# A change to a kernel

A Trainium2 kernel in Tile. Each change is traced through the code before it is run; then its result is given, and at the end why.

## The inputs

From the reference program:

~~~python
D_MODEL = 1024
BATCH = 1
SEQ = 1024
DEPTH = 1
CHUNK = 64
SUB = 16
N_SUB = CHUNK // SUB
EPS = 1e-6
A_HEADS = 8
A_DK = 128
A_KEY = A_HEADS * A_DK
A_DV = D_MODEL // A_HEADS
B_HEADS = 4
B_KEY = D_MODEL // 2
B_DK = B_KEY // B_HEADS
B_DV = D_MODEL // B_HEADS
B_RANK = 16
B_GATE_NORM = 16.0
C_HEADS = 8
C_DK = 128
C_KEY = C_HEADS * C_DK
C_DV = D_MODEL // C_HEADS
C_CONV = 4
C_QKV = 2 * C_KEY + D_MODEL
D_FF = 4 * D_MODEL
N_BRANCH = 3
SPLITS = (A_KEY, A_KEY, D_MODEL, D_MODEL,
          B_KEY, B_KEY, D_MODEL, B_RANK, D_MODEL,
          C_QKV, C_HEADS, C_HEADS, D_MODEL,
          N_BRANCH * D_MODEL)
N_IN = 2 * A_KEY + 2 * D_MODEL + 2 * B_KEY + 2 * D_MODEL + B_RANK + C_QKV + 2 * C_HEADS + D_MODEL + N_BRANCH * D_MODEL
kernel_name = 'hybrid_hgrn2_gla_gdn_encoder'
_first_inputs = setup_inputs
_narrow_inputs = setup_inputs
~~~

The reference program's inputs, by name, type and shape:

~~~text
x: float32 [1, 1024, 1024]
ln_mix_pre: float32 [1, 1024]
ln_mix_post: float32 [1, 1024]
ln_mlp_pre: float32 [1, 1024]
ln_mlp_post: float32 [1, 1024]
w_in: float32 [1, 1024, 14368]
hgrn_lb_logits: float32 [1, 1024]
gla_w_gk: float32 [1, 16, 512]
gla_b_gk: float32 [1, 512]
gdn_conv: float32 [1, 4, 3072]
gdn_a_log: float32 [1, 8]
gdn_dt_bias: float32 [1, 8]
hgrn_onorm: float32 [1, 128]
gla_onorm: float32 [1, 256]
gdn_onorm: float32 [1, 128]
w_out: float32 [1, 1024, 1024]
w_up: float32 [1, 1024, 4096]
w_down: float32 [1, 4096, 1024]
~~~

## The kernel

This version passes the check below. Parts that the changes do not touch are left out, as marked.

~~~python
from contextlib import ExitStack
import numpy as np
import concourse.bass as bass
import concourse.tile as tile
from concourse import mybir
from concourse._compat import with_exitstack
F32 = mybir.dt.float32
F32R = mybir.dt.float32r
I32 = mybir.dt.int32
AF = mybir.ActivationFunctionType
ALU = mybir.AluOpType
AX = mybir.AxisListType
PSUM = bass.MemoryType.PSUM
DRAM = bass.MemoryType.DRAM
P = 128
T = 1024
D = 1024
NK = 8
EPS = 1e-6
DK = 128
SLOT = 528
BIG = 1040
NEG = -1e30
LEVELS = (0, 1, 2, 4, 8, 16)
WTILES, UTILES, UIN, BIN, DEPTH, PLAIN = 26, 10, 5, 4, 5, 3
OFF = {}
# ... lines 27 to 32 left out
def _cols(name, start, n):
    return (OFF[name] + start, n)
# ... lines 35 to 51 left out
def layout(inputs):
    f = {k: np.asarray(v) for k, v in inputs.items()}
    w, up = f["w_in"][0], f["w_up"][0]
    def tiled(m):
        k, n = m.shape
        return np.ascontiguousarray(m.reshape(k // P, P, n).transpose(1, 0, 2))
    def take(segs):
        return tiled(np.concatenate([w[:, s:s + n] for s, n in segs], axis=1))
    def percol(v):
        return np.ascontiguousarray(v.reshape(-1, P).T)
    def rows(v):
        return np.ascontiguousarray(np.broadcast_to(v.reshape(1, -1), (P, v.size)))
    i = np.arange(P)
    masks = np.zeros((P, 6, 64), np.float32)
    masks[:, 0] = i[:, None] == 2 * np.arange(64)[None]
    masks[:, 1] = i[:, None] // 2 == np.arange(64)[None]
    for n, h in enumerate(LEVELS[2:]):
        blk = np.arange(64)[None] // h
        masks[:, 2 + n] = (i[:, None] // (2 * h) == blk) & (i[:, None] % (2 * h) < h)
    consts = np.zeros((P, 5, P), np.float32)
    consts[:, 4, :64] = i[:, None] % 64 == np.arange(64)[None]
# ... lines 73 to 76 left out
    return {
# ... lines 78 to 92 left out
        "dtb": rows(f["gdn_dt_bias"][0]),
        "masks": masks,
        "consts": consts,
    }
class Pipe:
    def __init__(self, ctx, tc, a, out):
        self.tc, self.nc, self.a, self.out = tc, tc.nc, a, out
        pool = lambda name, bufs=1, **k: ctx.enter_context(tc.tile_pool(name=name, bufs=bufs, **k))
        self.const = pool("const")
        self.hold = ExitStack()
        ctx.enter_context(tc.tile_pool(name="edge", bufs=1, side="right")).tile([P, 8], F32, name="edge")
        self.hp = self.hold.enter_context(tc.tile_pool(name="h", bufs=1, side="right"))
        self.dram = pool("scratch", space=DRAM)
        self.psum = ctx.enter_context(ExitStack())
        self.banks = ExitStack()
        self.pj = self.banks.enter_context(tc.tile_pool(name="pj", bufs=5, space=PSUM))
        self.mx = self.banks.enter_context(tc.tile_pool(name="mx", bufs=3, space=PSUM))
# ... lines 110 to 112 left out
    def name(self, s):
        self.n += 1
        return f"{s}_{self.n}"
    def scratch(self, s, shape):
        return self.dram.tile(list(shape), F32, name=self.name(s))
    def bank(self, s="mx"):
        return self.mx.tile([P, 512], F32, name=self.name(s), tag="mx")
    def pbank(self):
        return self.pj.tile([P, 512], F32, name=self.name("pj"), tag="pj")
    def m(self, s):
        return self.mp.tile([P, SLOT], F32, name=self.name(s), tag="m")
    def c(self, s):
        return self.cp.tile([P, 512], F32, name=self.name(s), tag="c")
    def e(self, s):
        return self.ep.tile([P, 512], F32, name=self.name(s), tag="e")
    def big(self, s, dt=F32, n=1024):
        return self.wp.tile([P, BIG], dt, name=self.name(s), tag="w")[:, :n]
    def w4(self, s, dt=F32):
        return self.big(s, dt)
    def tiny(self, s, n):
        return self.tp.tile([P, 64], F32, name=self.name(s), tag="tiny")[:, :n]
    def split(self, raw, hi, lo):
        return self.nc.scalar.copy(hi, raw), self.nc.vector.tensor_tensor(lo, raw, hi, ALU.subtract)
    def load_w(self, src, nk, width, late=None):
        with self.tc.high_priority(offset=self.ahead):
            return self._load_w(src, nk, width, late)
    def _load_w(self, src, nk, width, late):
        per = 1024 // width
        out = []
        for c in range(0, nk, per):
# ... lines 143 to 146 left out
            hi, lo = (pool.tile([P, BIG], F32R, name=self.name(n), tag="w")[:, :m * width] for n in ("whi", "wlo"))
# ... lines 148 to 151 left out
    def product(self, bank, stat, mov, close=True, opened=False, more=False):
        n = len(stat)
        def mm(x, y, first, last):
            self.nc.tensor.matmul(bank, x, y, start=first and not (opened or more), stop=last and close, skip_group_check=more)
        for k in range(n):
            (sh, sl), (mh, ml) = stat[k], mov[k]
            mm(sh, mh, k == 0, False)
            mm(sh, ml, False, False)
            mm(sl, mh, False, k == n - 1)
    def rsqrt(self, x, n):
        v = self.nc.vector
        y, t = self.tiny("rs_y", n), self.tiny("rs_t", n)
        v.tensor_scalar(y.bitcast(I32), x.bitcast(I32), 1, None, ALU.logical_shift_right)
        v.tensor_scalar(y.bitcast(I32), y.bitcast(I32), -1.0, float(0x5F3759DF), ALU.mult, ALU.add)
        v.tensor_scalar(x, x, -0.5, None, ALU.mult)
        for i in range(3):
            v.tensor_tensor(t, y, y, ALU.mult)
            v.tensor_tensor(t, t, x, ALU.mult)
            v.scalar_tensor_tensor(x if i == 2 else y, t, 1.5, y, ALU.add, ALU.mult)
    def soon(self):
        return self.tc.high_priority(offset=self.evac)
    def rstd(self, ms, eps):
        v = self.nc.vector
        y, t, h = self.tiny("rq_y", 1), self.tiny("rq_t", 1), self.tiny("rq_h", 1)
        self.nc.scalar.activation(y, ms, AF.Sqrt, bias=eps)
        v.tensor_scalar(h, ms, eps, -0.5, ALU.add, ALU.mult)
        v.reciprocal(y, y)
        v.tensor_tensor(t, y, y, ALU.mult)
        v.tensor_tensor(t, t, h, ALU.mult)
        v.scalar_tensor_tensor(h, t, 1.5, y, ALU.add, ALU.mult)
        return h
def load_consts(p):
    nc, c, a = p.nc, p.const, p.a
    cs = c.tile([P, 5, P], F32, name="cs")
    nc.sync.dma_start(cs, a["consts"])
    p.ident, p.tri, p.neg, p.ones = (cs[:, i, :] for i in range(4))
    p.fold = cs[:, 4, 0:64]
    p.lnpre = c.tile([P, 8], F32, name="lnpre")
    nc.sync.dma_start(p.lnpre, a["lnpre"])
def load_more(p):
    nc, c, a = p.nc, p.const, p.a
    mk = c.tile([P, 6, 64], F32, name="mk")
    nc.sync.dma_start(mk, a["masks"])
    p.masks = mk.bitcast(I32)
    for n, w in (("onorm", 512), ("lbl", 8), ("bgk", 4), ("alog", 8), ("dtb", 8)):
        t = c.tile([P, w], F32, name=n)
        nc.sync.dma_start(t, a[n])
        setattr(p, n, t)
    p.conv = c.tile([P, 24, 4], F32, name="conv")
    nc.sync.dma_start(p.conv, a["conv"])
    nc.vector.tensor_scalar(p.onorm, p.onorm, 0.5, None, ALU.mult)
def lower_bound(p):
    nc, v = p.nc, p.nc.vector
    mx, e, lb, om = (p.const.tile([P, 8], F32, name=n) for n in ("lb_mx", "lb_e", "lb", "lb_om"))
    v.tensor_copy(mx, p.lbl)
    v.tensor_tensor(e, p.lbl, mx, ALU.subtract)
    nc.scalar.activation(e, e, AF.Exp)
    v.reciprocal(mx, e)
    v.tensor_tensor(e, e, mx, ALU.mult)
    v.tensor_tensor(lb, e, e, ALU.subtract)
    v.tensor_scalar(lb, lb, 0.0, 1.0, ALU.max, ALU.min)
    v.tensor_scalar(om, lb, -1.0, 1.0, ALU.mult, ALU.add)
    p.lb, p.om = lb, om
def stage_in(p):
    nc, v = p.nc, p.nc.vector
    hi = p.hp.tile([P, NK, T], F32R, name="hT_hi", tag="hi")
    lo = p.hp.tile([P, NK, T], F32R, name="hT_lo", tag="lo")
    p.h = (hi, lo)
    def front(t):
        xs = []
        for j in range(2):
            xt = p.stage.tile([P, D], F32, name=p.name("x_in"), tag="x_in", bufs=4)
# ... lines 224 to 229 left out
        for xt in xs:
            junk, ms = p.stage.tile([P, D], F32, name=p.name("junk"), tag="junk"), p.tiny("ms_x", 1)
# ... lines 232 to 235 left out
    def back(t, xs):
        dst = slice(t * P, (t + 2) * P)
        for k0 in range(0, NK, 2):
            b = p.bank("xT")
            for i in range(2):
                for j in range(2):
                    o = (2 * i + j) * P
                    nc.tensor.transpose(b[:, o:o + P], xs[j][:, (k0 + i) * P:(k0 + i + 1) * P], p.ident)
            for i in range(2):
                k, s = k0 + i, b[:, 2 * i * P:2 * (i + 1) * P]
                nc.scalar.activation(hi[:, k, dst], s, AF.Identity, scale=p.lnpre[:, k:k + 1])
                v.scalar_tensor_tensor(lo[:, k, dst], s, p.lnpre[:, k:k + 1], hi[:, k, dst], ALU.mult, ALU.subtract)
    xs = front(0)
    yield
# ... lines 250 to 254 left out
def h_moving(p, half):
    s = slice(half * 512, half * 512 + 512)
    return [(p.h[0][:, k, s], p.h[1][:, k, s]) for k in range(NK)]
def h_stationary(p, t):
    s = slice(t * P, (t + 1) * P)
    return [(p.h[0][:, k, s], p.h[1][:, k, s]) for k in range(NK)]
def channel(w, j):
    return [(hi[:, j * P:(j + 1) * P], lo[:, j * P:(j + 1) * P]) for hi, lo in w]
def bc(ap, shape):
    return ap.broadcast_to(list(shape))
def small_part(p):
    nc, v, act = p.nc, p.nc.vector, p.nc.scalar
    wgk = p.m("wgk")[0:16, :512]
    nc.sync.dma_start(wgk, p.a["wgk"])
    sm = []
    for half in range(2):
        b = p.bank("smT")
        for c in range(4):
            nc.tensor.transpose(b[0:16, c * P:(c + 1) * P], p.narrow[:, half * 4 + c, 0:16], p.ident)
        s = p.m("sm")[0:16, :512]
        act.copy(s, b[0:16, :])
        sm.append(s)
    cab = p.narrow[:, :, 16:32].rearrange("p c (s h) -> p c s h", s=2)
    p.beta = p.const.tile([P, 64], F32, name="beta")
    act.activation(p.beta.rearrange("p (h c) -> p h c", h=8), cab[:, :, 1, :].rearrange("p c h -> p h c"), AF.Sigmoid)
    fb = []
    def decay_exp(heads):
        for hd in heads:
            for half in range(2):
                b = p.bank("fb")
                nc.tensor.matmul(b, wgk[:, hd * P:(hd + 1) * P], sm[half], start=True, stop=True)
                x, t = p.e("fbx"), p.m("fbt")[:, :512]
                act.activation(x, b, AF.Identity, bias=p.bgk[:, hd:hd + 1])
                act.activation(t, x, AF.Abs)
                act.activation(t, t, AF.Exp, scale=-1.0)
                fb.append((hd, half, x, t))
    def decay_log():
        for _, _, x, t in fb:
            act.activation(t, t, AF.Ln, bias=1.0)
            v.scalar_tensor_tensor(x, x, 0.0, t, ALU.min, ALU.subtract)
    def decay_end():
        for hd, half, x, t in fb:
            act.activation(x, x, AF.Exp, scale=1.0 / 16.0)
            p.fbd[hd, half] = p.scratch("fb", [P, 512])
            nc.scalar.dma_start(p.fbd[hd, half], x)
        fb.clear()
    p.dtd, p.fbd = {}, {}
    la = p.tiny("la", 64)
    u, t1 = p.tiny("sp_u", 64), p.tiny("sp_t", 64)
    ea = p.tiny("ea", 8)
    act.activation(ea, p.alog, AF.Exp)
    u3 = u.rearrange("p (h c) -> p h c", h=8)
    v.tensor_tensor(u3, cab[:, :, 0, :].rearrange("p c h -> p h c"), bc(p.dtb.unsqueeze(2), [P, 8, 8]), ALU.add)
    act.activation(t1, u, AF.Abs)
    act.activation(t1, t1, AF.Exp, scale=-1.0)
    decay_exp(range(4))
    act.activation(t1, t1, AF.Ln, bias=1.0)
    v.scalar_tensor_tensor(u, u, 0.0, t1, ALU.max, ALU.add)
    v.tensor_scalar(ea, ea, -1.0, None, ALU.mult)
    v.tensor_tensor(la.rearrange("p (h c) -> p h c", h=8), u3, bc(ea.unsqueeze(2), [P, 8, 8]), ALU.mult)
    decay_log()
    b = p.bank("cum")
    nc.tensor.matmul(b[:, 0:64], p.tri, la, start=True, stop=True)
    nc.tensor.matmul(b[:, 64:128], p.ones, la, start=True, stop=True)
    nc.tensor.matmul(b[0:64, 128:256], la, p.tri, start=True, stop=True)
    keep = lambda n, s=64: p.const.tile([P, s], F32, name=n)
    p.bcol, p.alast, p.ebcol, p.ekd = keep("bcol"), keep("alast"), keep("ebcol"), keep("ekd")
    v.tensor_copy(p.bcol, b[:, 0:64])
    v.tensor_tensor(p.ekd, b[:, 64:128], p.bcol, ALU.subtract)
    act.activation(p.ekd, p.ekd, AF.Exp)
    act.activation(p.alast, b[:, 64:128], AF.Exp)
    act.activation(p.ebcol, p.bcol, AF.Exp)
    br = p.m("brow")
    v.tensor_copy(br[0:64, 0:128], b[0:64, 128:256])
    act.activation(br[0:64, 128:256], br[0:64, 0:128], AF.Exp)
    p.brow, p.ebrow = p.scratch("brow", [64, P]), p.scratch("ebrow", [64, P])
    nc.sync.dma_start(p.brow, br[0:64, 0:128])
    nc.sync.dma_start(p.ebrow, br[0:64, 128:256])
    decay_end()
    yield
    for h in range(8):
        for half in range(2):
            bb = p.e("browb").rearrange("p (c i) -> p c i", c=4)
            r0 = h * 8 + half * 4
            nc.sync.dma_start(bb, p.brow[r0:r0 + 4, :].partition_broadcast(P))
            for c in range(4):
                v.scalar_tensor_tensor(bb[:, c, :], bb[:, c, :], p.bcol[:, r0 + c:r0 + c + 1], p.neg,
                                       ALU.subtract, ALU.add)
            act.activation(bb, bb, AF.Exp)
            d = p.scratch("dt", [P, 4, P])
            nc.scalar.dma_start(d, bb)
            p.dtd[h, half] = d
        if h % 2:
            yield
def conv_silu(p, project, ct, s):
    nc, v, act = p.nc, p.nc.vector, p.nc.scalar
    pad, acc = p.big("pad", n=BIG), p.big(s)
    v.memset(pad[:, 0:3], 0.0)
    for half in range(2):
        b, t = project(half), slice(half * 512, half * 512 + 512)
        with p.soon():
            act.copy(pad[:, 3 + half * 512:515 + half * 512], b)
            act.activation(acc[:, t], b, AF.Identity, scale=p.conv[:, ct, 3:4])
    for j in range(3):
        v.scalar_tensor_tensor(acc, pad[:, j:j + T], p.conv[:, ct, j:j + 1], acc, ALU.mult, ALU.add)
    act.activation(acc, acc, AF.Silu)
    return acc
def projected(p, w):
    def run(half):
        b = p.pbank()
        p.product(b, w, h_moving(p, half))
        return b
    return run
def keys_part(p, w, pair):
    nc, v = p.nc, p.nc.vector
    for j in range(2):
        h = 2 * pair + j
        full = conv_silu(p, projected(p, channel(w, j)), 8 + h, "ks")
        for half in range(2):
            ks = full[:, half * 512:half * 512 + 512]
            d = p.scratch("ks", [P, 512])
            nc.scalar.dma_start(d, ks)
            p.ksd[h, half] = d
            kb = p.bank("kk")
            for c in range(4):
                kc = ks[:, c * P:(c + 1) * P]
                nc.tensor.matmul(kb[:, c * P:(c + 1) * P], kc, kc, start=True, stop=True)
            dt = p.m("dt_in")[:, :512]
            nc.sync.dma_start(dt.rearrange("p (c i) -> p c i", c=4), p.dtd[h, half])
            nt = p.m("nt")[:, :512]
            v.tensor_tensor(nt, kb, dt, ALU.mult)
            n4 = nt.rearrange("p (c s i) -> p c s i", c=4, s=2)
            for a in range(2):
                r0 = a * 64 + h * 8 + half * 4
                nc.sync.dma_start(p.dgd[r0:r0 + 4].rearrange("c j i -> j c i"), n4[a * 64:a * 64 + 64, :, a, :])
            p.ntd[h, half] = p.scratch("nt", [64, 4, 64])
            nc.sync.dma_start(p.ntd[h, half], n4[0:64, :, 1, :])
def solve_part(p):
    nc, v = p.nc, p.nc.vector
    keep = lambda n, s=64: p.const.tile([P, s], F32, name=n)
    def turn(x, dst):
        w = p.m("turn")[:, :P]
        v.memset(w, 0.0)
        for a in (0, 64):
            v.tensor_copy(w[a:a + 64, a:a + 64], x[a:a + 64, :])
        b = p.bank("turn")
        nc.tensor.matmul(b[:, 0:64], w, p.fold, start=True, stop=True)
        v.tensor_copy(dst, b[:, 0:64])
    p.early.close()
    yp = p.early.enter_context(p.tc.tile_pool(name="solve", bufs=1, reuse_waits="tile"))
    sv = yp.tile([P, 64, 64], F32, name="sv", tag="y16")
    for i in range(4):
        nc.sync.dma_start(sv[:, 16 * i:16 * i + 16, :], p.dgd[:, 16 * i:16 * i + 16, :])
    diag = sv.rearrange("p j i -> p (j i)")[:, 0:4096:65]
    rows, brows = p.tiny("rows", 64), p.tiny("brows", 64)
    turn(p.beta, brows)
    v.tensor_scalar(rows, diag, EPS, None, ALU.add)
    p.rsqrt(rows, 64)
    v.scalar_tensor_tensor(brows, brows, -1.0, rows, ALU.mult, ALU.mult)
    turn(rows, p.rk)
    p.nrb, p.skbe, p.skd = keep("nrb"), keep("skbe"), keep("skd")
    v.scalar_tensor_tensor(p.nrb, p.rk, -1.0, p.beta, ALU.mult, ALU.mult)
    v.tensor_tensor(p.skbe, p.nrb, p.ebcol, ALU.mult)
    v.tensor_tensor(p.skd, p.rk, p.ekd, ALU.mult)
    yield
    v.tensor_tensor(sv, sv, bc(brows.unsqueeze(1), [P, 64, 64]), ALU.mult)
    yield
    v.tensor_tensor(sv, sv, bc(rows.unsqueeze(2), [P, 64, 64]), ALU.mult)
    v.memset(diag, 1.0)
    yield
    for j in range(1, 63):
        n = 63 - j
        lim = 512 // n
        for c0 in range(0, j, lim):
            m = min(lim, j - c0)
            t3 = yp.tile([P, 512], F32, name=p.name("sv_t"), tag="sv_t", bufs=2)[:, :m * n].rearrange("p (c i) -> p c i", c=m)
            v.tensor_tensor(t3, bc(sv[:, j, j + 1:64].unsqueeze(1), [P, m, n]),
                            bc(sv[:, c0:c0 + m, j:j + 1], [P, m, n]), ALU.mult)
            v.tensor_tensor(sv[:, c0:c0 + m, j + 1:64], sv[:, c0:c0 + m, j + 1:64], t3, ALU.add)
        yield
    p.zsd = p.scratch("zs", [P, 64, 64])
    nc.sync.dma_start(p.zsd, sv)
    p.xsd = p.scratch("xs", [64, 64, 64])
    for i0 in range(0, 64, 8):
        xt = p.m("xt")[0:64, :512].rearrange("p (i j) -> p i j", i=8)
        v.tensor_copy(xt, sv[0:64].rearrange("p j i -> p i j")[:, i0:i0 + 8, :])
        nc.sync.dma_start(p.xsd[:, i0:i0 + 8, :], xt)
    yield
def blocks(t, h):
    return t.rearrange("p (n two h) -> p n two h", two=2, h=h)
def linear_attention(p, q, qx, k, f, v_at, dv, o_out, ss_out):
    nc, v, act, mm = p.nc, p.nc.vector, p.nc.scalar, p.nc.tensor.matmul
    at = p.big("at")
    st = None
    nc.gpsimd.memset(at, 0.0)
    at3 = at.rearrange("p (c i) -> p c i", c=8)
    k3 = k.rearrange("p (c i) -> p c i", c=8)
    q3 = q.rearrange("p (c i) -> p c i", c=8)
    def put(lev, h, data, c=slice(0, 8)):
        dst = at.rearrange("p (c n two h) -> p c n two h", c=8, two=2, h=h)
        dst = dst[:, c, :, 0 if lev == 0 else 1, :]
        n = 64 // h
        mask = bc(p.masks[:, lev, :].rearrange("p (n h) -> p n h", h=h).unsqueeze(1), [P, c.stop - c.start, n, h])
        v.copy_predicated(dst, mask, data.rearrange("p c (n h) -> p c n h", h=h))
    def update(h):
        fb, qb, kb = blocks(f, h), blocks(q, h), blocks(k, h)
        n = 512 // h
        first, second = fb[:, :, 0, h - 1:h], fb[:, :, 1, h - 1:h]
        v.tensor_tensor(qb[:, :, 1, :], qb[:, :, 1, :], bc(first, [P, n, h]), ALU.mult)
        v.tensor_tensor(kb[:, :, 0, :], kb[:, :, 0, :], bc(second, [P, n, h]), ALU.mult)
        v.tensor_tensor(second, second, first, ALU.mult)
    b = p.bank("E").rearrange("p (c i) -> p c i", c=8)
    for c in range(8):
        mm(b[:, c, 0:64], k3[:, c, :], q3[:, c, 0:128:2], start=True, stop=True)
    put(0, 1, b[:, :, 0:64])
    f2, q2, k2 = blocks(f, 1), blocks(q, 1), blocks(k, 1)
    fe, fo = f2[:, :, 0, 0], f2[:, :, 1, 0]
    v.tensor_tensor(k2[:, :, 0, 0], k2[:, :, 0, 0], fo, ALU.mult)
    v.tensor_tensor(q2[:, :, 0, 0], q2[:, :, 0, 0], fe, ALU.mult)
    qx0 = qx.rearrange("p (c s i) -> p c s i", c=8, s=2)
    fo4 = f.rearrange("p (c i two) -> p c i two", c=8, two=2)[:, :, :, 1]
    qo4 = q.rearrange("p (c i two) -> p c i two", c=8, two=2)[:, :, :, 1]
    v.tensor_tensor(qo4, qx0[:, :, 0, :], fo4, ALU.mult)
    v.tensor_tensor(q2[:, :, 1, 0], q2[:, :, 1, 0], fe, ALU.mult)
    v.tensor_tensor(fo, fo, fe, ALU.mult)
    v.tensor_copy(qx0[:, :, 1, :].rearrange("p c (n h) -> p c n h", h=2),
             q.rearrange("p (c n two h) -> p c n two h", c=8, two=2, h=2)[:, :, :, 1, :])
    for c0 in (0, 4):
        b = p.bank("L12").rearrange("p (c i) -> p c i", c=4)
        for j in range(4):
            c = c0 + j
            mm(b[:, j, :], k3[:, c, :], qx[:, c * P:(c + 1) * P], start=True, stop=True)
        put(1, 1, b[:, :, 0:64], slice(c0, c0 + 4))
        put(2, 2, b[:, :, 64:128], slice(c0, c0 + 4))
    update(2)
    for lev, h in ((3, 4), (4, 8), (5, 16)):
        b = p.bank("L").rearrange("p (c i) -> p c i", c=8)
        qb = q.rearrange("p (c n two h) -> p c n two h", c=8, two=2, h=h)
        for c in range(8):
            mm(b[:, c, 0:64], k3[:, c, :], qb[:, c, :, 1, :], start=True, stop=True)
        put(lev, h, b[:, :, 0:64])
        update(h)
    b = p.bank("L32").rearrange("p (c i) -> p c i", c=8)
    for c in range(8):
        for s in (0, 64):
            mm(b[s:s + 32, c, 0:32], k3[:, c, s:s + 32], q3[:, c, s + 32:s + 64], start=True, stop=True)
    for s in (0, 64):
        act.copy(at3[s:s + 32, :, s + 32:s + 64], b[s:s + 32, :, 0:32])
    update(32)
    b = p.bank("L64").rearrange("p (c i) -> p c i", c=8)
    for c in range(8):
        mm(b[0:64, c, 0:64], k3[:, c, 0:64], q3[:, c, 64:128], start=True, stop=True)
    act.copy(at3[0:64, :, 64:128], b[0:64, :, 0:64])
    update(64)
    kt = []
    for c0 in (0, 4):
        b = p.bank("kT")
        for j in range(4):
            nc.tensor.transpose(b[:, j * P:(j + 1) * P], k3[:, c0 + j, :], p.ident)
        t = p.m("kT")[:, :512]
        act.copy(t, b)
        kt += [t[:, j * P:(j + 1) * P] for j in range(4)]
    per = 512 // dv
    for c0 in range(0, 8, per):
        sb = p.bank("Sd").rearrange("p (c i) -> p c i", c=per)
        ob = p.bank("o").rearrange("p (c i) -> p c i", c=per)
        for j in range(per):
            mm(sb[:, j, :], kt[c0 + j], v_at(c0 + j), start=True, stop=True)
        for j in range(per):
            c = c0 + j
            mm(ob[:, j, :], at3[:, c, :], v_at(c), start=True, stop=c == 0)
            if c:
                mm(ob[:, j, :], q3[:, c, :], st[:, :dv], start=False, stop=True)
            if c < 7:
                new = p.sp.tile([P, 256], F32, name=p.name("S"), tag="S")
                if c:
                    v.scalar_tensor_tensor(new[:, :dv], st[:, :dv], f[:, c * P + 127:c * P + 128], sb[:, j, :],
                                           ALU.mult, ALU.add)
                else:
                    v.tensor_copy(new[:, :dv], sb[:, j, :])
                st = new
        evac_o(p, ob, per, dv, c0, o_out, ss_out)
def evac_o(p, ob, per, dv, c0, o_out, ss_out):
    nc, act = p.nc, p.nc.scalar
    o = p.m("o")[:, :512]
    act.copy(o.rearrange("p (c i) -> p c i", c=per), ob)
    o3 = o.rearrange("p (c i) -> p c i", c=per)
    for j in range(per):
        junk = p.gp.tile([P, 256], F32, name=p.name("junk"), tag="gt")
        act.activation(junk[:, :dv], o3[:, j, :], AF.Square, accum_out=ss_out[:, c0 + j:c0 + j + 1])
        o_out.append(o3[:, j, :])
def decay_part(p, w, pair):
    nc, act = p.nc, p.nc.scalar
    for j in range(2):
        h = 2 * pair + j
        for half in range(2):
            b = p.pbank()
            p.product(b, channel(w, j), h_moving(p, half))
            f, k = p.m("f")[:, :512], p.m("k")[:, :512]
            with p.soon():
                act.activation(f, b, AF.Sigmoid)
                act.activation(k, b, AF.Sigmoid, scale=-1.0)
            act.activation(f, f, AF.Identity, scale=p.om[:, h:h + 1], bias=p.lb[:, h:h + 1])
            act.activation(k, k, AF.Identity, scale=p.om[:, h:h + 1])
            p.fad[h, half], p.kad[h, half] = p.scratch("fa", [P, 512]), p.scratch("ka", [P, 512])
            nc.scalar.dma_start(p.fad[h, half], f)
            nc.scalar.dma_start(p.kad[h, half], k)
def even(t):
    return t.rearrange("p (i two) -> p i two", two=2)[:, :, 0]
def odd(t):
    return t.rearrange("p (c i two) -> p c i two", c=4, two=2)[:, :, :, 1]
def first64(t):
    return t.rearrange("p (c s i) -> p c s i", c=4, s=2)[:, :, 0, :]
def a_project(p, w, h):
    nc, act = p.nc, p.nc.scalar
    q, qx, k, f = (p.big(n) for n in ("q", "qx", "k", "f"))
    for half in range(2):
        t = slice(half * 512, half * 512 + 512)
        b = p.pbank()
        p.product(b, w, h_moving(p, half))
        with p.soon():
            act.activation(even(q[:, t]), even(b), AF.Silu)
            act.activation(first64(qx[:, t]), odd(b), AF.Silu)
        nc.sync.dma_start(k[:, t], p.kad[h, half])
        nc.sync.dma_start(f[:, t], p.fad[h, half])
    return q, qx, k, f
def b_project(p, w, h):
    nc, act = p.nc, p.nc.scalar
    q, qx, k, f = (p.big(n) for n in ("q", "qx", "k", "f"))
    for half in range(2):
        t = slice(half * 512, half * 512 + 512)
        bq = p.pbank()
        p.product(bq, channel(w, 0), h_moving(p, half))
        s = DK ** -0.5
        with p.soon():
            act.activation(even(q[:, t]), even(bq), AF.Copy, scale=s)
            act.activation(first64(qx[:, t]), odd(bq), AF.Copy, scale=s)
        bk = p.pbank()
        p.product(bk, channel(w, 1), h_moving(p, half))
        with p.soon():
            act.copy(k[:, t], bk)
        nc.sync.dma_start(f[:, t], p.fbd[h, half])
    return q, qx, k, f
def token_pairs(p, w):
    for t in range(0, 8, 2):
        b = p.pbank().rearrange("p (t n) -> p t n", t=2)
        for j in range(2):
            p.product(b[:, j, :], h_stationary(p, t + j), w)
        yield t, b
def first_project(p, w, ready):
    tiles = []
    p.narrow = p.m("narrow")[:, :256].rearrange("p (t n) -> p t n", t=8)
    for t in range(8):
        if t % 2 == 0:
            ready()
        if t % 4 == 0:
            vt = p.w4("v").rearrange("p (t n) -> p t n", t=4)
        b = p.pbank()
        p.product(b[:, :288], h_stationary(p, t), w)
        with p.soon():
            p.nc.scalar.copy(vt[:, t % 4, :], b[:, 0:256])
            p.nc.vector.tensor_copy(p.narrow[:, t, :], b[:, 256:288])
        tiles.append(vt[:, t % 4, :])
    return tiles
def v_project(p, w):
    tiles = []
    for t, b in token_pairs(p, w):
        if t % 4 == 0:
            vt = p.w4("v").rearrange("p (t n) -> p t n", t=4)
        with p.soon():
            p.nc.scalar.copy(vt[:, t % 4:t % 4 + 2, :], b)
        tiles += [vt[:, t % 4, :], vt[:, t % 4 + 1, :]]
    return tiles
def c_project(p, w, h):
    q, vv = (conv_silu(p, projected(p, channel(w, i)), i * 16 + h, n) for i, n in enumerate(("cq", "cv")))
    return q, vv
def delta_rule(p, st, qs, vs, g, part, o_out, ss_out, sq_out):
    nc, v, act, mm = p.nc, p.nc.vector, p.nc.scalar, p.nc.tensor.matmul
    slots = [(j, c) for j in range(2) for c in range(2)]
    half, c0 = part // 2, part % 2 * 2
    rows = [(2 * g + j) * 8 + part * 2 for j in range(2)]
    first, last = part == 0, part == 3
    t0 = slice(part * 256, part * 256 + 256)
    def col(t, a=0, b=P):
        return t[a:b].rearrange("p (h c) -> p h c", c=8)[:, 2 * g:2 * g + 2, part * 2:part * 2 + 2]
    def one(t, j, c):
        return t[:, rows[j] + c:rows[j] + c + 1]
    def four(t):
        return t.rearrange("p (j c i) -> p j c i", j=2, c=2)
    def at_slot(t, j, c):
        return t[:, (2 * j + c) * P:(2 * j + c + 1) * P]
    k, dt, xl, eb = (p.c(n) for n in ("k_in", "dt_in", "xl", "eb"))
    z = p.m("z")[:, :512]
    z4, x5 = four(z), xl.rearrange("p (s j c i) -> p s j c i", s=2, j=2, c=2)
    z3 = z.rearrange("p (c i) -> p c i", c=4)
    x3 = xl.rearrange("p (s c i) -> p s c i", s=2, c=4)
    nc.gpsimd.memset(z3[64:128, :, 0:64], 0.0)
    for j in range(2):
        h, r = 2 * g + j, slice(rows[j], rows[j] + 2)
        r64 = slice(64 + rows[j], 66 + rows[j])
        nc.sync.dma_start(k[:, j * 256:j * 256 + 256], p.ksd[h, half][:, c0 * P:c0 * P + 256])
        nc.sync.dma_start(four(dt)[:, j], p.dtd[h, half][:, c0:c0 + 2, :])
        nc.sync.dma_start(four(eb)[:, j], p.ebrow[r, :].partition_broadcast(P))
        nc.sync.dma_start(z4[0:64, j, :, 0:64], p.zsd[r].rearrange("c j i -> j c i"))
        nc.sync.dma_start(z4[64:128, j, :, 64:128], p.zsd[r64].rearrange("c j i -> j c i"))
        nc.sync.dma_start(x5[0:64, 0, j], p.xsd[r].rearrange("c j i -> j c i"))
        nc.sync.dma_start(x5[0:64, 1, j], p.ntd[h, half][:, c0:c0 + 2, :])
    v.tensor_tensor(x5[0:64, 1], x5[0:64, 1], bc(col(p.rk, 0, 64).unsqueeze(3), [64, 2, 2, 64]), ALU.mult)
    b = p.bank("VT")
    b3 = b.rearrange("p (c i) -> p c i", c=4)
    for c in range(4):
        mm(b3[64:128, c, 0:64], x3[0:64, 1, c, :], x3[0:64, 0, c, :], start=True, stop=True)
    vt = x3[64:128, 0]
    v.tensor_tensor(x5[64:128, 0], four(b)[64:128, :, :, 0:64], bc(col(p.nrb, 64, 128).unsqueeze(3), [64, 2, 2, 64]), ALU.mult)
    b = p.bank("Z12").rearrange("p (c i) -> p c i", c=4)
    for c in range(4):
        mm(b[0:64, c, 0:64], vt[:, c, :], z3[64:128, c, 64:128], start=True, stop=True)
    v.tensor_copy(z3[0:64, :, 64:128], b[0:64, :, 0:64])
    b = p.bank("kTc")
    for c in range(4):
        nc.tensor.transpose(b[:, c * P:(c + 1) * P], k[:, c * P:(c + 1) * P], p.ident)
    kd, vb = p.c("kd"), p.m("vb")[:, :512]
    v.tensor_tensor(four(kd), four(b), bc(col(p.skd).unsqueeze(3), [P, 2, 2, P]), ALU.mult)
    b = p.bank("vTc")
    for j, c in slots:
        nc.tensor.transpose(at_slot(b, j, c), vs[j][:, t0][:, c * P:(c + 1) * P], p.ident)
    v.tensor_tensor(four(vb), four(b), bc(col(p.beta).unsqueeze(3), [P, 2, 2, P]), ALU.mult)
    at = p.m("atc")[:, :512]
    b = p.bank("kq")
    for j, c in slots:
        mm(at_slot(b, j, c), at_slot(k, j, c), qs[j][:, t0][:, c * P:(c + 1) * P], start=True, stop=True)
    for j, c in slots:
        v.scalar_tensor_tensor(at_slot(at, j, c), at_slot(b, j, c), one(p.rk, j, c), at_slot(dt, j, c), ALU.mult, ALU.mult)
    sq, qd = p.m("sq")[:, :512], p.m("qd")[:, :512]
    for j in range(2):
        act.activation(sq[:, j * 256:j * 256 + 256], qs[j][:, t0], AF.Square)
    b = p.bank("ssq")
    for c in range(4):
        mm(b[:, c:c + 1], sq[:, c * P:(c + 1) * P], p.ones[:, 0:1], start=True, stop=True)
    v.tensor_copy(sq_out, b[:, 0:4].rearrange("p (j c) -> p j c", j=2))
    for j in range(2):
# ... lines 696 to 698 left out
    for c in range(2):
        begun, end = not (first and c == 0), last and c == 1
        b = p.bank("vS").rearrange("p (j s i) -> p j s i", j=2, s=2)
        if begun:
            for j in range(2):
                mm(b[:, j, 1, :], at_slot(k, j, c), st[j][:, :P], start=True, stop=True)
            for j in range(2):
                v.scalar_tensor_tensor(at_slot(vb, j, c), b[:, j, 1, :], one(p.skbe, j, c), at_slot(vb, j, c), ALU.mult, ALU.add)
        for j in range(2):
            mm(b[:, j, 0, :], z3[:, 2 * j + c, :], at_slot(vb, j, c), start=True, stop=True)
        act.copy(four(vn)[:, :, c, :], b[:, :, 0, :])
        if not end:
            b = p.bank("dS")
            for j in range(2):
                mm(b[:, j * P:(j + 1) * P], at_slot(kd, j, c), at_slot(vn, j, c), start=True, stop=True)
        for j in range(2):
            if begun:
                mm(ob[:, 2 * j + c, :], at_slot(qd, j, c), st[j][:, :P], start=True, stop=False)
            mm(ob[:, 2 * j + c, :], at_slot(at, j, c), at_slot(vn, j, c), start=not begun, stop=True)
        for j in range(0 if end else 2):
            new = p.sp.tile([P, 256], F32, name=p.name("S"), tag="S")
# ... lines 720 to 727 left out
    for j, c in slots:
        junk = p.gp.tile([P, 256], F32, name=p.name("junk"), tag="gt")
        act.activation(junk[:, :P], at_slot(o, j, c), AF.Square, accum_out=ss_out[:, j, c:c + 1])
        o_out[j].append(at_slot(o, j, c))
def gates(p, w, onorm, o, rstd, y, first, store):
    nc, v, act = p.nc, p.nc.vector, p.nc.scalar
    for t, b in token_pairs(p, w):
        sg = p.gp.tile([P, 2, 256], F32, name=p.name("gs"), tag="gs")
# ... lines 736 to 738 left out
        gt = p.gp.tile([P, 2, 128], F32, name=p.name("gt"), tag="gt")
        v.scalar_tensor_tensor(gt, sg[:, :, 128:256], 1.0, sg[:, :, 0:128], ALU.add, ALU.mult)
        v.tensor_tensor(gt, gt, bc(onorm.unsqueeze(1), [P, 2, 128]), ALU.mult)
        y2 = y[t // 4][:, t % 4:t % 4 + 2, :]
        for j in range(2):
            dst = y2[:, j, :] if first else gt[:, j, :]
            v.scalar_tensor_tensor(dst, o[t + j], rstd[:, t + j:t + j + 1], gt[:, j, :], ALU.mult, ALU.mult)
        if not first:
            v.tensor_tensor(y2, y2, gt, ALU.add)
        if store is not None:
            nc.sync.dma_start(store[t * P:(t + 2) * P, :].rearrange("(t p) n -> p t n", p=P), y2)
ORDER = """
first small lb d0 a00 A00 VB0 k0 k1 k2 k3 a01 d1 inv1 d2 A01 inv12 b0 B0 Ga00 d3 inv18 Ga01 Gb00 solved
Gb01 c00 a10 c01 C0 VA1 A10 Gc00 c11 Gc01 a11 A11 b1 VB1 B1 c10 Gb10 Ga10 Ga11 C1 a20 VA2 A20
a21 Gb11 Gc10 A21 b2 VB2 B2 c20 Gb20 Ga20 c21 Gc11 C2 a30 VA3 Ga21 Gb21 A30 a31 Gc20 A31 b3 VB3 B3
c30 Gb30 Gc21 Ga31 c31 Ga30 C3 Gb31 Gc30 Gc31
""".split()
def mixers(p):
    nc, v = p.nc, p.nc.vector
    a = p.a
    p.rk = p.const.tile([P, 64], F32, name="rk")
# ... lines 760 to 768 left out
    def advance(n):
        def run():
            for _ in range(n):
                next(solver, None)
        return [(None, run)]
    def solved():
        for _ in solver:
            pass
        p.early.close()
        p.late = ExitStack()
        p.cp = p.late.enter_context(p.tc.tile_pool(name="cp", bufs=10, reuse_waits="tile"))
    G = [{} for _ in range(4)]
    def start(g):
        for n, w in (("ra", 16), ("rb", 8), ("rc", 16), ("sq", 16)):
            G[g][n] = p.rp.tile([P, w], F32, name=p.name(n), tag=n)
        G[g]["oa"], G[g]["ob"], G[g]["oc"] = [[], []], [[]], [[], []]
    def values(n, g):
        def run(w):
            G[g][n] = v_project(p, w)
        return [(w256((n, g)), run)]
    def a_in(g, j):
        def run(w):
            G[g]["A", j] = a_project(p, w, 2 * g + j)
        return [(w128(("A", 2 * g + j)), run)]
    def b_in(g):
        def run(w):
            G[g]["B"] = b_project(p, w, g)
        return [(w256(("B", g)), run)]
    def c_in(g, j):
        def run(w):
            G[g]["C", j] = c_project(p, w, 2 * g + j)
        return [(w256(("C", 2 * g + j)), run)]
    def mix_a(g, j):
        def run():
            if "oa" not in G[g]:
                start(g)
            linear_attention(p, *G[g].pop(("A", j)), lambda t: G[g]["VA"][t][:, j * 128:(j + 1) * 128], 128,
                             G[g]["oa"][j], G[g]["ra"][:, j * 8:j * 8 + 8])
        return [(None, run)]
    def mix_b(g):
        def run():
            linear_attention(p, *G[g].pop("B"), lambda t: G[g]["VB"][t], 256, G[g]["ob"][0], G[g]["rb"][:, 0:8])
        return [(None, run)]
    def mix_c(g):
        def run():
            st = [None, None]
            qs, vs = zip(*(G[g].pop(("C", j)) for j in range(2)))
            for part in range(4):
                s = slice(part * 2, part * 2 + 2)
                rc, sq = (G[g][n].rearrange("p (j t) -> p j t", j=2)[:, :, s] for n in ("rc", "sq"))
                delta_rule(p, st, qs, vs, g, part, G[g]["oc"], rc, sq)
        return [(None, run)]
    def gate(branch, g, j):
        def run(w):
            H = G[g]
# ... lines 824 to 858 left out
    def keys(pair):
        return [(w256(("ck", pair)), lambda w: keys_part(p, w, pair))]
    def decays(pair):
        return [(w256(("af", pair)), lambda w: decay_part(p, w, pair))]
    small = small_part(p)
    more = [(None, lambda: next(small))]
    def first():
        with p.tc.tile_pool(name="stage", bufs=1) as p.stage:
            stage = stage_in(p)
            next(stage)
            load(order[0])
            load(order[1])
            G[0]["VA"] = first_project(p, loaded.pop(order[0]), lambda: next(stage))
        p.early = ExitStack()
        p.ep = p.early.enter_context(p.tc.tile_pool(name="early", bufs=8, reuse_waits="tile"))
        load_more(p)
# ... lines 875 to 886 left out
    def load(i):
        if i not in loaded:
            loaded[i] = p.load_w(*steps[i][0])
# ... lines 890 to 898 left out
def out_proj(p):
    nc, v, act = p.nc, p.nc.vector, p.nc.scalar
    hi = p.hp.tile([P, NK, T], F32R, name="h2_hi", tag="hi")
    lo = p.hp.tile([P, NK, T], F32R, name="h2_lo", tag="lo")
    p.x1d = [p.scratch("x1", [P, D]) for _ in range(8)]
    def lift(t):
# ... lines 905 to 911 left out
        for c in range(2):
# ... lines 913 to 915 left out
            yh = p.mp.tile([P, SLOT], F32R, name=p.name("yh"), tag="m")[:, :512]
            yl = p.mp.tile([P, SLOT], F32R, name=p.name("yl"), tag="m")[:, :512]
# ... lines 918 to 920 left out
    def mult(yT):
        banks = []
        for c in range(2):
            b = p.pbank()
            p.product(b, yT, w[c])
            banks.append(b)
        return banks
    def residual(t, banks):
        e, ms = p.tiny("e_o", 1), p.tiny("ms_o", 2)
        xs = []
        for c in range(2):
            x, z = p.first.tile([P, 512], F32, name=p.name("x_res"), tag="first"), p.m("mixed")[:, :512]
# ... lines 933 to 948 left out
    def turn(t, h2):
        for c in range(2):
            b = p.bank("h2T")
            for k in range(4):
                nc.tensor.transpose(b[:, k * P:(k + 1) * P], h2[c][:, k * P:(k + 1) * P], p.ident)
            b3 = b.rearrange("p (k i) -> p k i", k=4)
            d = (slice(None), slice(4 * c, 4 * c + 4), slice(t * P, (t + 1) * P))
            p.split(b3, hi[d], lo[d])
    yT = [lift(0), lift(1)]
# ... lines 958 to 980 left out
def up_first(p):
    act = p.nc.scalar
    w = []
    with p.tc.high_priority(offset=0):
        for q in range(0, 4, 2):
            raw = p.w4("wraw")
            p.nc.sync.dma_start(raw.rearrange("p (k n) -> p k n", n=512), p.a["wup"][0][:, q:q + 2, :])
            for i in range(2):
                if q + i == 0:
                    hi, lo = (p.mp.tile([P, SLOT], F32R, name=p.name(n), tag="m")[:, :512] for n in ("whi", "wlo"))
                else:
                    both = (p.wq if q == 0 else p.wp).tile([P, BIG], F32R, name=p.name("wboth"), tag="w")
# ... lines 993 to 995 left out
    def run():
        p.u0 = {}
        for j in range(2):
            for i in range(2):
                b = p.pbank()
                stat = [(hi[:, k * P:(k + 1) * P], lo[:, k * P:(k + 1) * P]) for hi, lo in w[2 * i:2 * i + 2] for k in range(4)]
                p.product(b, stat, h_moving(p, j))
                t = p.first.tile([P, 512], F32, name=p.name("u0"), tag="first")
                act.activation(t, b, AF.Relu)
                act.activation(t, t, AF.Square)
                p.u0[i, j] = t
    return run
def mlp(p):
    nc, v, act = p.nc, p.nc.vector, p.nc.scalar
    ps_pool = p.psum.enter_context(p.tc.tile_pool(name="ps", bufs=8, space=PSUM, reuse_waits="tile"))
    left = ExitStack()
    wp = left.enter_context(p.tc.tile_pool(name="mw", bufs=WTILES, reuse_waits="tile"))
    upper = ExitStack()
    up = upper.enter_context(p.tc.tile_pool(name="mu", bufs=UTILES, reuse_waits="tile"))
    comb = ExitStack()
    cp = comb.enter_context(p.tc.tile_pool(name="comb", bufs=1, side="right", reuse_waits="tile"))
    def bank():
        return ps_pool.tile([P, 512], F32, name=p.name("ps"), tag="ps")
    def wt(s, dt=F32):
        return wp.tile([P, 512], dt, name=p.name(s), tag="mw")
    def ut(s):
        return up.tile([P, 512], F32, name=p.name(s), tag="mu")
    def halves(raw):
        hi, lo = wt("whi", F32R), wt("wlo", F32R)
        p.split(raw, hi, lo)
        return hi, lo
    def add(dst, x, y):
        v.tensor_tensor(dst, x, y, ALU.add)
    def sub(dst, x, y):
        v.tensor_tensor(dst, x, y, ALU.subtract)
    hi, lo = p.h
    def block(kh, j):
        r = (slice(None), slice(4 * kh, 4 * kh + 4), slice(512 * j, 512 * j + 512))
        return hi[r], lo[r]
    B = {"11": block(0, 0), "12": block(0, 1), "21": block(1, 0), "22": block(1, 1)}
    T = {}
    for n in ("T1", "T2", "T3"):
        T[n] = tuple(cp.tile([P, 4, 512], F32R, name=n + x) for x in ("hi", "lo"))
    T["T4"] = B["12"]
    def combine(k):
        r = {}
        for n in ("11", "12", "21", "22"):
            r[n] = ut("r" + n)
            add(r[n], B[n][0][:, k, :], B[n][1][:, k, :])
        sub(r["11"], r["12"], r["11"])
        sub(r["12"], r["22"], r["12"])
        sub(r["22"], r["22"], r["11"])
        sub(r["21"], r["21"], r["22"])
        for n, x in (("T1", "11"), ("T3", "12"), ("T2", "22")):
            p.split(r[x], T[n][0][:, k, :], T[n][1][:, k, :])
        return r["21"]
    def mov(x):
        return [(x[0][:, k, :], x[1][:, k, :]) for k in range(4)]
    def stat(w):
        return [(w[0][:, k * P:(k + 1) * P], w[1][:, k * P:(k + 1) * P]) for k in range(4)]
    ud = {}
    def keep(n, m, t):
        ud[n, m] = p.scratch("ud", [P, 512])
        nc.gpsimd.dma_start(ud[n, m], t)
    def squared(t):
        act.activation(t, t, AF.Relu)
        act.activation(t, t, AF.Square)
    def spread(m, c):
        a11, a21, a12, a22 = c
        s1, s2, s3, s4 = (ut(f"us{i}") if m < PLAIN else first(f"us{i}") for i in range(1, 5))
        keep("A11", m, a11)
        keep("A12", m, a12)
        keep("A22", m, a22)
        add(s1, a21, a22)
        sub(s2, s1, a11)
        sub(s3, a11, a21)
        sub(s4, a12, s2)
        for i, t in enumerate((s1, s2, s3, s4)):
            keep(f"S{i + 1}", m, t)
    def first(s):
        return p.first.tile([P, 512], F32, name=p.name(s), tag="first")
    def load_up(m):
        with p.tc.high_priority(offset=p.ahead):
            raw = [wt("uraw") for _ in range(4)]
            for q in range(4):
                nc.sync.dma_start(raw[q], p.a["wup"][m, :, q, :])
        return raw
# ... lines 1083 to 1100 left out
    def up_fast(m, raw):
# ... lines 1102 to 1115 left out
        X, Z, Y = bank(), bank(), bank()
# ... lines 1117 to 1146 left out
    dp = right.enter_context(p.tc.tile_pool(name="dw", bufs=1, side="right", reuse_waits="tile"))
    def cached(n, kk):
        return dp.tile([P, 512], F32, name=p.name(n), tag=f"{n}{kk}")
    def acc(s):
        return [dp.tile([P, 512], F32, name=f"{s}_{tt}") for tt in range(4)]
    c22, c12 = ([cached(n, kk) for kk in range(16)] for n in "cb")
    q1, q5 = (acc(n) for n in ("q1", "q5"))
    uin = [dp.tile([P, 512], F32, name=p.name("uin"), tag=f"uin{i}") for i in range(UIN)]
    b21 = [dp.tile([P, 512], F32, name=p.name("b21"), tag=f"b21{i}") for i in range(BIN)]
    c11 = [cached("a", kk) for kk in range(16)]
    u2 = acc("u2")
    row = dp.tile([P, 1024], F32, name="row3")
    turns = [0, 0]
    def load_u(n, kk):
        i = turns[0]
        turns[0] += 1
        t = uin[i] if i < UIN else dp.tile([P, 512], F32, name=p.name("uin"), tag=f"uin{i % UIN}")
        return t, nc.sync.dma_start(t, ud[n, kk])
    def operand(n, kk, get):
# ... lines 1166 to 1168 left out
        if n == "B21" or n == "T4":
            i = turns[1]
            turns[1] += 1
            t = b21[i] if i < BIN else dp.tile([P, 512], F32, name=p.name("b21"), tag=f"b21{i % BIN}")
# ... lines 1173 to 1192 left out
        def get(t, kk, kh, nh):
            with p.tc.high_priority(offset=p.ahead), p.tc.issue_after(ins.ins):
                nc.sync.dma_start(t, p.a["wdown"][kk, :, kh, nh, :])
# ... lines 1196 to 1202 left out
    def tiles(u, tt):
        return [(u[0][:, tt * P:(tt + 1) * P], u[1][:, tt * P:(tt + 1) * P])]
# ... lines 1205 to 1226 left out
    def partial(t, z, ms, c):
        act.activation(spare(t, 2), z, AF.Square, scale=D ** -0.5, accum_out=ms[:, c:c + 1])
    def spare(t, i):
        return cached("c", t % 4 * 4 + i)
    def finish(t, zs, x1, ms, first):
        v.tensor_scalar(ms[:, 2:3], ms[:, first:first + 1], EPS, None, ALU.add)
        r = p.rstd(ms[:, 1 - first:2 - first], ms[:, 2:3])
        for c in (first, 1 - first):
            s = slice(c * 512, (c + 1) * 512)
            o = spare(t, 3) if t > 3 and c != first else zs[c]
            v.scalar_tensor_tensor(o, zs[c], r, row[:, s], ALU.mult, ALU.mult)
            v.tensor_tensor(o, o, x1[c], ALU.add)
            nc.sync.dma_start(p.out[t * P:(t + 1) * P, s], o)
    def residual(t):
        x1 = [spare(t, c) for c in range(2)]
        for c in range(2):
            nc.gpsimd.dma_start(x1[c], p.x1d[t][:, c * 512:(c + 1) * 512])
        return x1
    low = []
    def high(tt):
        ms = p.tiny("ms_f", 3)
        add(u2[tt], Z[tt], u2[tt])
        partial(tt, q1[tt], ms, 0)
        partial(tt, u2[tt], ms, 1)
        finish(tt, [q1[tt], u2[tt]], residual(tt), ms, 0)
    def wait(tt):
        hs = p.tiny("ms_g", 3)
        partial(4 + tt, q5[tt], hs, 1)
        low.append((hs, residual(4 + tt)))
    Y, X = [bank() for _ in range(4)], [bank() for _ in range(4)]
# ... lines 1257 to 1259 left out
    Z = [bank() for _ in range(4)]
# ... lines 1261 to 1272 left out
def hybrid_encoder_kernel(ctx: ExitStack, tc: tile.TileContext, a: dict, out: bass.AP):
    p = Pipe(ctx, tc, a, out)
    p.tp = ctx.enter_context(tc.tile_pool(name="tiny", bufs=12))
    p.eps = p.const.tile([P, 1], F32, name="eps")
    p.nc.vector.memset(p.eps, EPS)
    p.nc.scalar.activation(p.tiny("warm", 1), p.eps, AF.Sqrt)
    with ExitStack() as mid:
        p.wp = mid.enter_context(tc.tile_pool(name="w", bufs=16))
        p.mp = mid.enter_context(tc.tile_pool(name="m", bufs=17))
        with ExitStack() as mix:
            p.sp, p.gp, p.rp = (mix.enter_context(tc.tile_pool(name=n, bufs=b)) for n, b in (("sp", 4), ("gp", 2), ("rp", 2)))
            mixers(p)
            p.late.close()
        p.first = p.hold.enter_context(tc.tile_pool(name="first", bufs=4, side="right", reuse_waits="tile"))
        p.wq = mid.enter_context(tc.tile_pool(name="wq", bufs=5, reuse_waits="tile"))
# ... lines 1288 to 1290 left out
_INS = ['x', 'ln_mix_pre', 'ln_mix_post', 'ln_mlp_pre', 'ln_mlp_post', 'w_in', 'hgrn_lb_logits', 'gla_w_gk',
        'gla_b_gk', 'gdn_conv', 'gdn_a_log', 'gdn_dt_bias', 'hgrn_onorm', 'gla_onorm', 'gdn_onorm', 'w_out',
        'w_up', 'w_down']
def kernel(**inputs):
# ... lines 1295 to 1298 left out
    for name, v in layout({n: inputs[n] for n in _INS}).items():
        v = np.ascontiguousarray(v)
        arrays[f"in_{name}_dram"] = v
        args[name] = nc.dram_tensor(f"in_{name}_dram", v.shape, mybir.dt.from_np(v.dtype), kind="ExternalInput").ap()
    out = nc.dram_tensor("out_0_dram", (T, D), F32, kind="ExternalOutput").ap()
# ... lines 1304 to 1308 left out
~~~

## The check

Each version is built for the chip and then run in the instruction-level simulator with its race detector on. The run must end, and the outputs must be finite and agree with the reference within bounds. A version can fail by a data race, a semaphore race, a deadlock, NaN or inf, wrong values, a read of memory that it has not written, or a refusal by the build. The simulator fills memory that was never written with NaN and refuses most reads of bytes that still belong to an earlier tile. Tile gives a tile its slot at its first write; tiles of one tag take their slots in the order in which the code first writes them, while other ready work may be reordered; a deadlock over slots is found when the kernel is built.

## Change 1, to the kernel above

~~~diff
--- before.py
+++ after.py
@@ -453,9 +453,12 @@
     def put(lev, h, data, c=slice(0, 8)):
         dst = at.rearrange("p (c n two h) -> p c n two h", c=8, two=2, h=h)
         dst = dst[:, c, :, 0 if lev == 0 else 1, :]
-        n = 64 // h
-        mask = bc(p.masks[:, lev, :].rearrange("p (n h) -> p n h", h=h).unsqueeze(1), [P, c.stop - c.start, n, h])
-        v.copy_predicated(dst, mask, data.rearrange("p c (n h) -> p c n h", h=h))
+        w = 16 // h
+        for s in range(0, P, 32):
+            n, e = slice(s // 32 * w, s // 32 * w + w), slice(s // 2, s // 2 + 16)
+            mask = p.masks[s:s + 32, lev, e].rearrange("p (n h) -> p n h", h=h).unsqueeze(1)
+            v.copy_predicated(dst[s:s + 32, :, n, :], bc(mask, [32, c.stop - c.start, w, h]),
+                              data[s:s + 32, :, e].rearrange("p c (n h) -> p c n h", h=h))
     def update(h):
         fb, qb, kb = blocks(f, h), blocks(q, h), blocks(k, h)
         n = 512 // h
@@ -464,8 +467,10 @@
         v.tensor_tensor(kb[:, :, 0, :], kb[:, :, 0, :], bc(second, [P, n, h]), ALU.mult)
         v.tensor_tensor(second, second, first, ALU.mult)
     b = p.bank("E").rearrange("p (c i) -> p c i", c=8)
+    quads = range(0, P, 32)
     for c in range(8):
-        mm(b[:, c, 0:64], k3[:, c, :], q3[:, c, 0:128:2], start=True, stop=True)
+        for s in quads:
+            mm(b[s:s + 32, c, s // 2:s // 2 + 16], k3[:, c, s:s + 32], q3[:, c, s:s + 32:2], start=True, stop=True)
     put(0, 1, b[:, :, 0:64])
     f2, q2, k2 = blocks(f, 1), blocks(q, 1), blocks(k, 1)
     fe, fo = f2[:, :, 0, 0], f2[:, :, 1, 0]
@@ -483,7 +488,10 @@
         b = p.bank("L12").rearrange("p (c i) -> p c i", c=4)
         for j in range(4):
             c = c0 + j
-            mm(b[:, j, :], k3[:, c, :], qx[:, c * P:(c + 1) * P], start=True, stop=True)
+            q2c = qx[:, c * P:(c + 1) * P].rearrange("p (s i) -> p s i", s=2)
+            b2 = b[:, j, :].rearrange("p (s i) -> p s i", s=2)
+            for s in quads:
+                mm(b2[s:s + 32, :, s // 2:s // 2 + 16], k3[:, c, s:s + 32], q2c[:, :, s // 2:s // 2 + 16], start=True, stop=True)
         put(1, 1, b[:, :, 0:64], slice(c0, c0 + 4))
         put(2, 2, b[:, :, 64:128], slice(c0, c0 + 4))
     update(2)
@@ -491,7 +499,9 @@
         b = p.bank("L").rearrange("p (c i) -> p c i", c=8)
         qb = q.rearrange("p (c n two h) -> p c n two h", c=8, two=2, h=h)
         for c in range(8):
-            mm(b[:, c, 0:64], k3[:, c, :], qb[:, c, :, 1, :], start=True, stop=True)
+            for s in quads:
+                n = slice(s // (2 * h), (s + 32) // (2 * h))
+                mm(b[s:s + 32, c, s // 2:s // 2 + 16], k3[:, c, s:s + 32], qb[:, c, n, 1, :], start=True, stop=True)
         put(lev, h, b[:, :, 0:64])
         update(h)
     b = p.bank("L32").rearrange("p (c i) -> p c i", c=8)
~~~

### Trace

**Step 1, the hunks.**
- (a) `put`: one `copy_predicated` over 128 partitions becomes four over 32 partitions each. It touches `at` (SBUF), `p.masks` and a PSUM bank, with new names `w`, `s`, `n`, `e`.
- (b) Bank "E": eight matmuls of [128,64] become 32 of [32,16]. `quads` is new.
- (c) Bank "L12": four matmuls of [128,128] per bank become 16 of [32,2,16], with views `q2c` and `b2`.
- (d) Bank "L" at h = 4, 8, 16: 8 matmuls become 32. `n`, a slice, is new in this loop.
- No tag, pool, tile shape or handwritten semaphore changes, so space is unchanged.

**Step 2, does each mask live only inside the kept blocks?**
Every quadrant s keeps columns `e = slice(s // 2, s // 2 + 16)`.
- Level 0: `i == 2 * j`. For i = 32..63, j = 16..31, and e for s=32 is 16..32. For i = 96..127, j = 48..63, and e for s=96 is 48..64.
- Level 1: `i // 2 == j` gives the same ranges.
- Levels 2 to 5 use `LEVELS[2:]` = 2, 4, 8, 16 with `i // (2h) == j // h`. At h=16 and i = 64..95, i//32 = 2, so j = 32..47, which is e for s=64. At h=2 and i = 96..99, i//4 = 24, so j = 48, 49, inside 48..64.

Columns outside e have a zero mask on those partitions, so the old copy changed nothing there. `nc.gpsimd.memset(at, 0.0)` still supplies the zeros.

**Step 3, do the slices in `put` agree in shape and place?**
`dst` after indexing is [P, C, 64/h, h].
- h=1: w=16, and s=32 gives n = 16..32.
- h=4: w=4, and s=96 gives n = 12..16, so columns 12·4 = 48 to 64, equal to e.
- h=16: w=1, and s=96 gives n = 3..4, columns 48..64.

The mask is [32,16], then [32,w,h], then [32,1,w,h], broadcast to [32,C,w,h]. The data is [32,C,16], then [32,C,w,h]. All three match for C=8 and for C=4 with `slice(c0, c0 + 4)`.

**Step 4, is the new `copy_predicated` legal on the Vector engine?**
Mask and destination start at partition s in SBUF, and data starts at s in PSUM; s is 0, 32, 64 or 96. There is one PSUM tensor input.

The Trainium skill, on VectorE, describes a hang for two SBUF tensor inputs starting in different quadrants. Here the mask and destination share a quadrant, so even counting the destination as read, the instruction is not of that kind. The neighbouring `tensor_tensor` calls in `update` have both inputs at quadrant 0.

Destination free steps are 128 (c), 2h (n), 1 (h). With n cut to w these no longer merge, leaving up to three free dimensions. The unchanged `bc(col(p.rk, 0, 64).unsqueeze(3), [64, 2, 2, 64])` has steps 8, 1, 0, also three that cannot merge, though in `tensor_tensor`. A limit specific to the predicated copy is not printed, so a small doubt stays.

**Step 5, bank "E".**
First trip, c=0, s=0: output `b[0:32, 0, 0:16]`, stationary `k3[:, 0, 0:32]`, moving `q3[:, 0, 0:32:2]`, 16 columns. Middle, c=3, s=64: `b[64:96, 3, 32:48]`, moving columns 64, 66, …, 94, which are queries 2j for j = 32..47. Last, c=7, s=96: `b[96:128, 7, 48:64]`, moving 96..126.

Output row i is key s+i and column j is query 2j, as the old product had it. Contraction is still over 128 partitions, so values agree.

**Step 6, is an output at partition 32 or 96 allowed?**
The printed L32 code uses starts 0 and 64 with 32 columns. The TensorE text of the Trainium skill gives the column tile as the output's start partition, at 0/32/64/96, and reports 16 tiles of 32×32 measured. M=32 fills a quadrant exactly. Operands start at partition 0, so the row tile is 0 with all 128 rows. The rule admits it; a tighter check inside the builder would be the remaining risk.

**Step 7, does `start=True` damage neighbours?**
Each matmul opens and closes its own group. A later `first_mm` in the same bank and quadrant (next c) clears bits, not data. No later matmul accumulates into a finished block, and the columns are disjoint: c·64 + s/2 onward. Nothing is lost.

**Step 8, bank "L12".**
`q2c` is [128,2,64]: slot 0 holds odd queries, slot 1 the h=2 queries from the `tensor_copy` above. For j=0, s=0, output `b2[0:32, :, 0:16]` covers columns 0..15 and 64..79. For j=3, s=96, it covers 48..63 and 112..127 of that chunk. Output [32,2,16] meets moving [128,2,16]. `put(1, …)` reads `b[:, :, 0:64]` at e and `put(2, …)` reads 64..127 at e: exactly the written columns.

The output is two runs inside one bank; the PSUM page describes strided matmul outputs as setting bits only on the columns addressed, so it is a workable form.

**Step 9, bank "L".**
- h=4: s=32 gives n = 4..8, 4·4 = 16 query columns.
- h=8: s=64 gives n = 4..6, 16 columns.
- h=16: s=96 gives n = 3..4, 16 columns.

Column j of the old result was block j//h, offset j%h; n·h starts at s/2, so placement agrees. The old code already paired a 2-D output with a `[n, h]` moving pattern.

**Step 10, can unwritten PSUM be read?**
Off-block columns now stay unwritten in these banks, and stale bytes or NaN there would matter if read. `data[s:s + 32, :, e]` reads quadrant s, columns e only, for every c that the loops wrote. The question closes there.

**Step 11, order and collisions.**
Tile orders each predicated copy after the matmuls writing its region. If a copy of quadrant 0 overlapped a matmul into quadrant 96, the PSUM page measures different quadrants of one bank as clean. By the AWS guide quoted on the PSUM page, matmuls in different column tiles may access one bank at the same time; different row tiles may not at the same time, but every new matmul spans all rows from 0. `update` still writes q and k after the matmuls reading them, under Tile's tracking.

**Step 12, names.**
`s` in `rearrange(..., s=2)` is a keyword, separate from the loop variable. The outer `n` has no later use; `put` and `update` own theirs. `quads` is a reusable range.

**Step 13, weighing.**
No fault was found. The riskiest access is the PSUM read of a partly written bank, closed by `data[s:s + 32, :, e]` matching `b[s:s + 32, c, s // 2:s // 2 + 16]`. The residual doubt is a build refusal over start partition 96 or the predicated copy's dimensions. The forecast is a pass.

Verdict before the run: it passes the check (chance of passing: 84 in 100).

### Result

The version passed the check.

## Why change 1 passed

A near version read memory that it had not written, or went out of bounds:

~~~text
RuntimeError: Attempt to read data for psum tensor E_187_1031 (id: 42) accessed memory that's potentially conflicting with
  - fb_129_715 (line 119, id: 33)
~~~

From that version to this one:

~~~diff
--- before.py
+++ after.py
@@ -454,7 +454,10 @@
         dst = at.rearrange("p (c n two h) -> p c n two h", c=8, two=2, h=h)
         dst = dst[:, c, :, 0 if lev == 0 else 1, :]
-        n = 64 // h
-        mask = bc(p.masks[:, lev, :].rearrange("p (n h) -> p n h", h=h).unsqueeze(1), [P, c.stop - c.start, n, h])
-        v.copy_predicated(dst, mask, data.rearrange("p c (n h) -> p c n h", h=h))
+        w = 16 // h
+        for s in range(0, P, 32):
+            n, e = slice(s // 32 * w, s // 32 * w + w), slice(s // 2, s // 2 + 16)
+            mask = p.masks[s:s + 32, lev, e].rearrange("p (n h) -> p n h", h=h).unsqueeze(1)
+            v.copy_predicated(dst[s:s + 32, :, n, :], bc(mask, [32, c.stop - c.start, w, h]),
+                              data[s:s + 32, :, e].rearrange("p c (n h) -> p c n h", h=h))
     def update(h):
         fb, qb, kb = blocks(f, h), blocks(q, h), blocks(k, h)
~~~

The risk is the read side. The narrowed loop writes `b[s:s + 32, c, s // 2:s // 2 + 16]`: four [32,16] blocks per chunk, one quarter of the [128,64] product. The rest of the bank keeps whatever an earlier `mx` tile left.

In the passing version `put` reads `data[s:s + 32, :, e]` with `e` = `slice(s // 2, s // 2 + 16)`, exactly the quadrant and columns the matmuls wrote. For s=96 both are partitions 96..127, columns 48..63. Values survive because every mask entry outside those blocks is zero and `nc.gpsimd.memset(at, 0.0)` supplies the zeros.

The near version differs only in `put`: `v.copy_predicated(dst, mask, data.rearrange(...))` over all partitions and 64 columns per chunk. Its message names the read of `E_187_1031` and the earlier `fb_129_715`, a tile from `p.bank("fb")` sharing the tag `mx`. Three quarters of that read were bytes E had never written.

The deciding rule is the checker's: a predicated copy's read of bytes still belonging to an earlier tile is refused, even where a zero mask would discard them. The old kernel's full-height matmuls wrote every column `put` read. The near version on a chip: not run.

The trace in hindsight. Step 10 decided it: it asked whether columns off the blocks are read and closed the question with `data[s:s + 32, :, e]`, the very line the near version lacks. Steps 2, 3, 5, 8 and 9 supply the matching ranges, and they recount correctly: 32 matmuls in banks "E" and "L", 16 in "L12", and the mask columns inside `e` at every level.

No step that the verdict rests on is false; step 1 slips in listing `n` among the new names of `put`, where the old line `n = 64 // h` already had it. The doubts of steps 4 and 6, over the predicated copy's dimensions and outputs starting at partitions 32 and 96, are settled for the build and the simulator. Chip behaviour was not run. No step rests on a left-out line.

To carry over. When matmuls are narrowed to write only part of a PSUM bank, compare the partitions and columns of every later read with the written blocks; a zero mask on a predicated copy does not stop the checker counting the read.
